# A change to a kernel

A Trainium2 kernel in Tile for eight cores. Each change is traced through the code before it is run; then its result is given, and at the end why.

## The inputs

From the reference program:

~~~python
D_MODEL = 1024
BATCH = 1
SEQ = 512
DEPTH = 2
HEAD_DIM = 64
N_HEADS = D_MODEL // HEAD_DIM
N_MIXERS = 2
N_RWKV = (DEPTH + 1) // 2
N_FOX = DEPTH // 2
RWKV_DECAY_LORA = 64
RWKV_AAA_LORA = 64
RWKV_GATE_LORA = 128
GN_EPS = 64e-5
Q_BLOCK = 128
N_EXPERTS = 16
N_GROUPS = 4
EXPERTS_PER_GROUP = N_EXPERTS // N_GROUPS
TOP_K = 2
D_EXPERT = 512
EXPERT_BLOCK = 128
LN_EPS = 1e-5
ALPHA = (2 * DEPTH) ** 0.25
BETA = (8 * DEPTH) ** -0.25
kernel_name = "hybrid_rwkv7_fox_sharedrouter_moe_deepnorm"
_drawn_inputs = setup_float32
def setup_float32(seed: int = 0) -> dict:
    key = jax.random.key(0)
    ks = jax.random.split(key, 32)
    D, H, N, L_A, L_B = D_MODEL, N_HEADS, HEAD_DIM, N_RWKV, N_FOX
    nrm = lambda i, shape, sc: jax.random.normal(ks[i], shape, jnp.float32) * sc
    unif = lambda i, shape: jax.random.uniform(ks[i], shape, jnp.float32)
    inv = D ** -0.5
    v_cols = jnp.concatenate([jnp.ones((2 * D,)), jnp.full((D,), BETA), jnp.ones((H,))]).astype(jnp.float32)
    return {
        "x": nrm(0, (BATCH, SEQ, D), 1.0),
        "rw_mix": unif(1, (L_A, 6, D)),
        "rw_wr": nrm(2, (L_A, D, D), inv),
        "rw_wk": nrm(3, (L_A, D, D), inv),
        "rw_wv": nrm(4, (L_A, D, D), inv * BETA),
        "rw_wo": nrm(5, (L_A, D, D), inv * BETA),
        "rw_w0": -6.0 + 5.0 * unif(6, (L_A, D)),
        "rw_w1": nrm(7, (L_A, D, RWKV_DECAY_LORA), inv),
        "rw_w2": nrm(8, (L_A, RWKV_DECAY_LORA, D), 0.1 * RWKV_DECAY_LORA ** -0.5),
        "rw_a0": nrm(9, (L_A, D), 0.1),
        "rw_a1": nrm(10, (L_A, D, RWKV_AAA_LORA), inv),
        "rw_a2": nrm(11, (L_A, RWKV_AAA_LORA, D), 0.1 * RWKV_AAA_LORA ** -0.5),
        "rw_g1": nrm(12, (L_A, D, RWKV_GATE_LORA), inv),
        "rw_g2": nrm(13, (L_A, RWKV_GATE_LORA, D), RWKV_GATE_LORA ** -0.5),
        "rw_kk": 0.85 + nrm(14, (L_A, D), 0.05),
        "rw_ka": 1.0 + nrm(15, (L_A, D), 0.05),
        "rw_rk": nrm(16, (L_A, H, N), 0.1),
        "rw_gn_g": 1.0 + nrm(17, (L_A, D), 0.02),
        "rw_gn_b": nrm(18, (L_A, D), 0.02),
        "fx_w_in": nrm(19, (L_B, D, 3 * D + H), inv) * v_cols,
        "fx_b_f": 3.0 + nrm(20, (L_B, H), 0.5),
        "fx_wo": nrm(21, (L_B, D, D), inv * BETA),
        "router_w": nrm(22, (D, N_EXPERTS), inv),
        "router_bias": nrm(23, (N_EXPERTS,), 0.01),
        "moe_w_gate": nrm(24, (DEPTH, N_EXPERTS, D, D_EXPERT), inv * BETA),
        "moe_w_up": nrm(25, (DEPTH, N_EXPERTS, D, D_EXPERT), inv * BETA),
        "moe_w_down": nrm(26, (DEPTH, N_EXPERTS, D_EXPERT, D), D_EXPERT ** -0.5 * BETA),
        "ln_g": 1.0 + nrm(27, (DEPTH, 2, D), 0.02),
        "ln_b": nrm(28, (DEPTH, 2, D), 0.02),
    }
def setup_float32(seed=0):
    import zlib
    import numpy as np
    out = dict(_drawn_inputs(seed))
    spreads = {}
    factors = {'rw_w1': 8.0,
     'rw_w2': 8.0,
     'rw_a0': 5.776,
     'rw_a1': 6.151,
     'rw_a2': 6.462,
     'rw_kk': 5.909,
     'rw_ka': 5.362,
     'rw_rk': 2.668,
     'rw_gn_g': 71.776,
     'rw_gn_b': 69.248,
     'fx_b_f': 32.328,
     'router_bias': 16.482}
    for name, (base, spread) in spreads.items():
        noise = np.random.default_rng([zlib.crc32(name.encode()), seed]).standard_normal(out[name].shape)
        drawn = base * np.exp(spread * noise) if base else spread * noise
        out[name] = __import__('jax').numpy.asarray(drawn.astype(out[name].dtype))
    for name, factor in factors.items():
        out[name] = (out[name] * factor).astype(out[name].dtype)
    return out
def setup_inputs():
    return {k: jnp.asarray(v).astype(jnp.bfloat16) for k, v in setup_float32(0).items()}
~~~

## The kernel

This version passes the check below. Parts that the changes do not touch are left out, as marked.

~~~python
import math
from contextlib import ExitStack
import numpy as np
import ml_dtypes
from concourse import mybir
import concourse.bass as bass
from concourse.kernels.custom_comms.mesh import tile_mesh_allgather_device, tile_mesh_alltoall_device
DBG = {}
DBGON = False
BF = mybir.dt.bfloat16
F32 = mybir.dt.float32
ALU = mybir.AluOpType
ACT = mybir.ActivationFunctionType
AX = mybir.AxisListType
G8 = [list(range(8))]
ALL8 = ("core_a", "core_b", "hbm")
ALPHA = math.sqrt(2.0)
KAPPA = math.exp(-0.5)
LN_EPS = 1e-5
GN_EPS = 64e-5
def input_shard_spec():
    return {
        "rw_wr": (None, None, ALL8),
# ... lines 24 to 33 left out
        "rw_gn_g": (None, ALL8),
        "rw_gn_b": (None, ALL8),
        "fx_b_f": (None, ALL8),
    }
def _consts():
# ... lines 39 to 42 left out
    def add(name, a):
        nonlocal pos
        cols[name] = (pos, pos + a.shape[1])
        pos += a.shape[1]
# ... lines 47 to 52 left out
    add("xup", low1.T + np.eye(128))
    add("upi", up_incl)
    add("mask2", np.concatenate([up_strict, up_incl], 1))
# ... lines 56 to 58 left out
    add("hsel", np.stack([(i < 64) * 1.0, (i >= 64) * 1.0], 1))
    blk = i[:, None] // 64 == i[None, :] // 64
    add("cent", np.eye(128) - blk / 64.0)
    add("tri64", (blk & up_incl.astype(bool)) * 1.0)
    add("ntri64", (blk & up_incl.astype(bool)) * -1.0)
    add("ones64", blk * 1.0)
    add("c65", (i[:, None] % 64 == 0) * np.full((1, 8), 65.0))
    add("iota", np.broadcast_to(np.arange(1, 65)[None, :], (128, 64)))
# ... lines 67 to 70 left out
def _eye():
    return np.concatenate([np.eye(128), np.stack([np.arange(128) < 64, np.arange(128) >= 64], 1) * 1.0, np.tile(np.arange(8)[None, :] > 0, (128, 1)) * 1.0], 1).astype(ml_dtypes.bfloat16)
# ... lines 73 to 78 left out
def kernel(tc, ins, outs):
    nc = tc.nc
    V, S, P, T, SP = nc.vector, nc.scalar, nc.gpsimd, nc.tensor, nc.sync
    out = outs[0]
    mm = T.matmul
    with tc.sbuf_pool(name="w", bufs=1) as wp, ExitStack() as es:
        def sb(shape, dt, name):
# ... lines 86 to 97 stand in the diff
            d = nc.dram_tensor("dbg_" + name, list(shape), dt)
            SP.dma_start(out=d[tuple(slice(None) for _ in shape)], in_=tile_[:])
            DBG["dbg_" + name] = 1
        es.enter_context(tc.manual_schedule(engines={mybir.EngineType.SP}))
        cnp, cc = _consts()
        cdram = nc.inline_tensor(cnp, name="cbf")
        c32dram = nc.inline_tensor(_consts32(), name="cf32")
        e0dram = nc.inline_tensor(_eye(), name="ceye")
        C = sb([128, cnp.shape[1]], BF, "C")
        C32 = sb([128, 384], F32, "C32")
        E0 = sb([128, 138], BF, "E0")
        def c_(name):
            a, b = cc[name]
            return C[:, a:b]
        eye = E0[:, 0:128]
        hsel = E0[:, 128:130]
# ... lines 114 to 116 left out
        S.dma_start(out=xo_n[:], in_=ins["x"][0, bass.ds(pid_a * 64, 64), :])
        S.dma_start(out=xp_n[:], in_=ins["x"][0, bass.ds((pid_a * 64 + 511) & 511, 1), :])
        tc.keep_in_program_order(S.preload_act_table_set("exp_and_others"))
        SP.dma_start(out=E0[:], in_=e0dram[:, :])
        mix = sr([128, 6, 8], BF, "mix")
        SP.dma_start(out=mix[:], in_=ins["rw_mix"][0].rearrange("j (p k) -> p j k", p=128))
        w1 = sr([128, 8, 64], BF, "w1")
        a1 = sr([128, 8, 64], BF, "a1")
        g1 = sr([128, 8, 128], BF, "g1")
        SP.dma_start(out=w1[:], in_=ins["rw_w1"][0].rearrange("(p k) n -> p k n", p=128))
        SP.dma_start(out=a1[:], in_=ins["rw_a1"][0].rearrange("(p k) n -> p k n", p=128))
        SP.dma_start(out=g1[:], in_=ins["rw_g1"][0].rearrange("(p k) n -> p k n", p=128))
        wk = sr([128, 8, 128], BF, "wk")
        wr = sr([128, 8, 128], BF, "wr")
        wv = sr([128, 8, 128], BF, "wv")
# ... lines 132 to 138 stand in the diff
        wa2 = sr([128, 128], BF, "wa2")
        SP.dma_start(out=wa2[0:64, :], in_=ins["rw_w2"][0])
# ... lines 141 to 146 stand in the diff
        P.memset(zero[:], 0.0)
        gneps = sr([128, 1], F32, "gneps")
        P.memset(gneps[:], GN_EPS)
        rst = sr([128, 4, 129], F32, "rst")
        P.memset(rst[:], 1.0)
# ... lines 152 to 165 stand in the diff
        def n4(t):
            return t.rearrange("p (n t) -> p n t", n=4)
        def b4(ap):
            return ap.unsqueeze(1).broadcast_to([128, 4, 128])
        def warm(n):
            pw = ps([128, 512], F32, "warm")
            for _ in range(n):
                mm(pw[:], lhsT=eye, rhs=zl[2, 0][:].rearrange("p n t -> p (n t)"), start=True, stop=True)
        def mixed(wt, j, n, name, eng):
            w_b = sr([128, 8, n], BF, name)
            eng.tensor_tensor(out=w_b[:], in0=wt[:], in1=mix[:, j, :].unsqueeze(2).broadcast_to([128, 8, n]), op=ALU.mult)
            return w_b
        w1b = mixed(w1, 1, 64, "w1b", V)
        zl = {}
        for b in (2, 4, 8, 16, 32, 64):
            for h in range(2):
                zl[b, h] = sr([128, 4, 128], BF, "zl%d%d" % (b, h))
        def zl_fill(bs):
# ... lines 184 to 199 stand in the diff
        xx = sr([128, 8, 64], BF, "xx")
# ... lines 201 to 206 stand in the diff
        lora = ((pl[0:64, :], w1, w1b), (pl[64:128, :], a1, a1b), (pl2[:], g1, g1b))
        for o, w_, wb_ in lora:
            for k in range(8):
                mm(o, lhsT=w_[:, k, :], rhs=xown[:, k, :], start=k == 0, stop=False, skip_group_check=True)
        for o, w_, wb_ in lora:
            for k in range(8):
                mm(o, lhsT=wb_[:, k, :], rhs=xx[:, k, :], start=False, stop=k == 7, skip_group_check=True)
        warm(3)
        lo_m = sr([128, 2, 64], BF, "lo_m")
        lo_t = sr([128, 64], F32, "lo_t")
# ... lines 217 to 246 stand in the diff
            SP.dma_start(out=xres[64 * h : 64 * h + 64, :], in_=ins["x"][0, bass.ds(pid_sp * 64, 64), 512 * h : 512 * h + 512])
        SP.dma_start(out=C32[:], in_=c32dram[:, :])
        gT = sb([128, 2, 2, 8], BF, "gT")
        for j, n in enumerate(("ln_g", "ln_b")):
            for l in range(2):
                SP.dma_start(out=gT[:, j, l, :].rearrange("p (h q) -> p h q", h=4), in_=ins[n][l, 0].rearrange("(h p q) -> p h q", h=4, q=2))
        rw = sb([128, 8, 16], BF, "rw")
        SP.dma_start(out=rw[:].rearrange("p (h q) n -> p h (q n)", h=4), in_=ins["router_w"].rearrange("(h p q) n -> p h (q n)", h=4, q=2))
        wo = sb([128, 8, 1024], BF, "wo")
        SP.dma_start(out=wo[:], in_=ins["rw_wo"][0].rearrange("(k p) n -> p k n", p=128))
        lnp = sb([128, 2, 4, 512], BF, "lnp")
        for j, n in enumerate(("ln_g", "ln_b")):
            for h in range(2):
                src = ins[n].rearrange("(o i) j f -> o (i j) f", o=1)[:, :, 512 * h : 512 * h + 512]
                SP.dma_start(out=lnp[64 * h : 64 * h + 64, j, :, :], in_=src.broadcast_to([64, 4, 512]))
        rb = sb([128, 16], BF, "rb")
        SP.dma_start(out=rb[:], in_=ins["router_bias"].rearrange("(o n) -> o n", o=1).broadcast_to([128, 16]))
# ... lines 264 to 270 left out
        def load_moe(l):
            for e in range(2):
                i = 2 * l + e
                for t, n in ((wg, "moe_w_gate"), (wu, "moe_w_up"), (wd, "moe_w_down")):
                    src = ins[n][l, bass.ds(pid_sp + 8 * e, 1)].rearrange("o (k p) n -> p (o k) n", p=128)
                    SP.dma_start(out=t[i][:], in_=src)
        load_moe(0)
        wqk = sb([128, 8, 386], BF, "wqk")
        for j in range(3):
            SP.dma_start(out=wqk[:, :, 128 * j : 128 * j + 128], in_=ins["fx_w_in"][0, :, bass.ds(pid_sp * 128 + 1024 * j, 128)].rearrange("(k p) n -> p k n", p=128))
        SP.dma_start(out=wqk[:, :, 384:386], in_=ins["fx_w_in"][0, :, bass.ds(pid_sp * 2 + 3072, 2)].rearrange("(k p) n -> p k n", p=128))
# ... lines 282 to 297 stand in the diff
            def one(k):
                mm(p_[:], lhsT=wts[0][:, k, :], rhs=xa[:, :, k, :], start=k == 0, stop=False, skip_group_check=True)
            def two(k):
                mm(p_[:, 1:449].rearrange("p (r t) -> p r t", t=64), lhsT=wts[1][:, k, :], rhs=xa[:, 0:7, k, :], start=False, stop=False, skip_group_check=True)
                mm(p_[:, 449:512], lhsT=wts[1][:, k, :], rhs=xa[:, 7, k, 0:63], start=False, stop=k == 7, skip_group_check=True)
            todo = [(one, k) for k in range(8)] + [(two, k) for k in range(8)]
# ... lines 304 to 307 left out
            return p_, go
        kps, kgo = proj(wk_, "kps")
        kgo(8)
        wps = ps([128, 8, 64], F32, "wps")
        mm(wps[:], lhsT=wa2[0:64, :], rhs=lo_a[0:64, :, 0, :], start=True, stop=True)
        aps = ps([128, 8, 64], F32, "aps")
        mm(aps[:], lhsT=wa2[64:128, :], rhs=lo_a[64:128, :, 0, :], start=True, stop=True)
        kgo(8)
        thw = sr([128, 512], F32, "thw")
        S.activation(out=thw[:], in_=wps[:].rearrange("p r t -> p (r t)"), func=ACT.Tanh, bias=pf[:, 0:1], scale=0.5)
        tha = sr([128, 512], BF, "tha")
        S.activation(out=tha[:], in_=aps[:].rearrange("p r t -> p (r t)"), func=ACT.Tanh, bias=pf[:, 1:2], scale=0.5)
        V.tensor_scalar(out=sg[:, :, 1:129], in0=thw[:].rearrange("p (n t) -> p n t", n=4), scalar1=0.5, scalar2=0.5, op0=ALU.mult, op1=ALU.add)
        cum = sr([128, 4, 129], F32, "cum")
        V.tensor_tensor_scan(out=cum[:].rearrange("p n t -> p (n t)"), data0=rst[:].rearrange("p n t -> p (n t)"), data1=sg[:].rearrange("p n t -> p (n t)"), initial=0.0, op0=ALU.mult, op1=ALU.add)
        cm = sr([128, 4, 129], F32, "cm")
        V.tensor_tensor(out=cm[:], in0=cum[:], in1=cum[:, :, 64:65].broadcast_to([128, 4, 129]), op=ALU.subtract)
        kkr = sr([128, 4, 128], BF, "kkr")
        S.activation(out=kkr[:], in_=n4(kps[:]), func=ACT.Copy, scale=pf[:, 2:3])
        Pe = sr([128, 4, 129], BF, "Pe")
# ... lines 328 to 340 stand in the diff
        ssp = ps([128, 4, 2], F32, "ssp")
        for n in range(4):
            mm(ssp[:, n, :], lhsT=sq[:, 128 * n : 128 * n + 128], rhs=hsel, start=True, stop=True)
        r2 = sr([128, 4, 2], F32, "r2")
        V.tensor_scalar(out=r2[:], in0=ssp[:], scalar1=1e-24, scalar2=None, op0=ALU.max)
# ... lines 346 to 355 stand in the diff
        for n in range(4):
# ... lines 357 to 363 stand in the diff
            p1 = ps([128, 4, 128], F32, "p1")
            for n in range(4):
                mm(p1[:, n, :], lhsT=bT[hs, n, :], rhs=KR[hs, n, 0, :], start=True, stop=True)
            nit = sr([128, 4, 128], BF, "nit%d" % h)
            xt = sr([128, 4, 128], BF, "xt%d" % h)
            V.tensor_tensor(out=nit[:], in0=p1[:], in1=b4(c_("nups")), op=ALU.mult)
# ... lines 370 to 430 stand in the diff
        def gram_q_ev(h):
            raw = sr([128, 4, 128], BF, "rawq%d" % h)
# ... lines 433 to 487 stand in the diff
                for n in range(3):
                    mm(p_[hs, n, :], lhsT=ktok[:, n, hs], rhs=vc[:, n, hs], start=False, stop=True, skip_group_check=True)
# ... lines 490 to 510 stand in the diff
                return t[:].rearrange("p m (c two b) -> p m c two b", two=2, b=b)[:, :, :, par, :]
            def cb_(t):
                return t[:].rearrange("p m (c b) -> p m c b", b=b)
            lv = c_("lv%d" % b).rearrange("p (c b) -> p c b", b=b).unsqueeze(1).broadcast_to([128, 4, 64 // b, b])
            pzs = []
            for h in range(2):
                pz = ps([128, 4, 64], F32, "pz")
                for m in range(4):
                    mm(pz[:, m, :], lhsT=NIT[h][:, m, :], rhs=ev(X[h], 0)[:, m], start=True, stop=True)
# ... lines 520 to 526 stand in the diff
                if b < 64:
                    px = ps([128, 4, 64], F32, "px")
                    for m in range(4):
                        mm(px[:, m, :], lhsT=XT[h][:, m, :], rhs=ev(Z, 0)[:, m], start=True, stop=True)
# ... lines 531 to 554 stand in the diff
        pe = ps([128, 4, 128], F32, "pe")
        for h in range(2):
            hs = slice(64 * h, 64 * h + 64)
            for n in range(3):
                mm(pcs[hs, n, :], lhsT=btok[:, n, hs], rhs=NW[h][:, n, 0:64], start=False, stop=True, skip_group_check=True)
            for n in (1, 2):
                mm(pa[hs, n - 1, :], lhsT=NW[h][:, n, 64:128], rhs=btok[:, n, hs], start=True, stop=True)
# ... lines 562 to 565 left out
        for h in range(2):
            for n in range(4):
                mm(yp[:, h, n, :], lhsT=QT[h][:, n, :], rhs=NW[h][:, n, 0:64], start=False, stop=True, skip_group_check=True)
        Cs = sr([128, 3, 64], F32, "Cs")
        ST = sr([128, 3, 64], BF, "ST")
        V.tensor_scalar(out=ST[:, 0, :], in0=pcs[:, 0, :], scalar1=dsc[:, 0:1], scalar2=None, op0=ALU.mult)
        AT = sr([128, 2, 64], BF, "AT")
        V.tensor_tensor(out=AT[:], in0=pa[:], in1=eyeh[:].unsqueeze(1).broadcast_to([128, 2, 64]), op=ALU.add)
        V.tensor_tensor(out=Cs[:, 1:3], in0=pcs[:, 1:3], in1=dsc[:, 1:3].unsqueeze(2).broadcast_to([128, 2, 64]), op=ALU.mult)
        ET = sr([128, 4, 128], BF, "ET")
        def et(a, b):
            V.tensor_tensor(out=ET[:, a:b], in0=pe[:, a:b], in1=KR[:, a:b, 1, :], op=ALU.add)
        def state(n):
            pst = ps([128, 64], F32, "pst")
            for h in range(2):
                hs = slice(64 * h, 64 * h + 64)
                mm(pst[hs, :], lhsT=AT[hs, n - 1, :], rhs=ST[hs, n - 1, :], start=True, stop=True, skip_group_check=True)
            V.scalar_tensor_tensor(out=ST[:, n, :], in0=pst[:], scalar=dsc[:, n : n + 1], in1=Cs[:, n, :], op0=ALU.mult, op1=ALU.add)
        def y_last(n):
            for h in range(2):
                hs = slice(64 * h, 64 * h + 64)
                mm(yp[:, h, n, :], lhsT=ET[hs, n, :], rhs=ST[hs, n - 1, :], start=False, stop=True, skip_group_check=True)
        ysend = sr([128, 8, 64], BF, "ysend")
        ss = [sr([128, 2, 2], F32, "ss%d" % p) for p in range(2)]
        yt = [sr([128, 2, 2, 64], BF, "yt%d" % p) for p in range(2)]
        def y_stats(p):
# ... lines 592 to 608 stand in the diff
        state(2)
        et(2, 4)
        y_stats(0)
        y_last(2)
        y_last(3)
# ... lines 614 to 620 stand in the diff
        cw = sb([128, 2, 2, 16], F32, "cw")
        V.tensor_tensor(out=gw[:].rearrange("p a b k n -> p (a b) k n"), in0=rw[:].unsqueeze(1).broadcast_to([128, 4, 8, 16]), in1=gT[:].rearrange("p a b k -> p (a b) k").unsqueeze(3).broadcast_to([128, 4, 8, 16]), op=ALU.mult)
        pw = ps([128, 2, 2, 16], F32, "pw")
        for a in range(2):
            for l in range(2):
                for k in range(8):
                    mm(pw[:, a, l, :], lhsT=c_("ones"), rhs=gw[:, a, l, k, :], start=k == 0, stop=k == 7)
        S.copy(out=cw[:], in_=pw[:])
        ms_cm.__exit__(None, None, None)
        pp_cm.__exit__(None, None, None)
        pools.append(es.enter_context(tc.psum_pool(name="ps", bufs=8)))
        zpp = []
        for pc in range(2):
            zp = ps([128, 256], F32, "zp")
            for k in range(8):
                for h in range(2):
                    c0 = 512 * h + 256 * pc
                    mm(zp[64 * h : 64 * h + 64, :], lhsT=yrecv[:, k, :], rhs=wo[:, k, c0 : c0 + 256], start=k == 0, stop=k == 7, skip_group_check=True)
            zpp.append(zp)
        rp_cm.__exit__(None, None, None)
        lp = es.enter_context(tc.sbuf_pool(name="l", bufs=1))
        t2 = es.enter_context(tc.sbuf_pool(name="t2", bufs=2))
        def sl_(shape, dt, name):
            return lp.tile(shape, dt, name=name)
# ... lines 645 to 651 left out
        V.tensor_scalar(out=rb5[:], in0=rb[:], scalar1=0.5, scalar2=None, op0=ALU.add)
# ... lines 653 to 656 left out
        iota = c_("iota")
        def wo_stage(recv, w_):
            zps = []
            for pc in range(2):
                zp = ps([128, 256], F32, "zp")
                for k in range(8):
                    for h in range(2):
                        c0 = 512 * h + 256 * pc
                        mm(zp[64 * h : 64 * h + 64, :], lhsT=recv[:, k, :], rhs=w_[:, k, c0 : c0 + 256], start=k == 0, stop=k == 7, skip_group_check=True)
                zps.append(zp)
            return zps
        def to_T(src, dst, pc, strided=False):
            pt = ps([128, 2, 128], BF, "pt")
            for jj in range(2):
                j = 2 * pc + jj
                T.transpose(out=pt[:, jj, :], in_=src[:, 256 * pc + jj : 256 * pc + 256 : 2] if strided else src[:, 128 * j : 128 * j + 128], identity=eye)
            S.copy(out=dst[:].rearrange("p (h j) t -> p j h t", h=2)[:, 2 * pc : 2 * pc + 2], in_=pt[:].rearrange("p j (h t) -> p j h t", h=2))
        def layer_norm(zps, res, ln, route=False, last=False):
            z = t2.tile([128, 512], F32, name="z")
            s6 = t2.tile([128, 2, 6], F32, name="s6")
            zT = t2.tile([128, 8, 64], BF, name="zT", bufs=1)
            zb = t2.tile([128, 512], BF, name="zb", bufs=1)
            for pc in range(2):
# ... lines 680 to 682 left out
                if route:
                    S.copy(out=zb[:, cs], in_=z[:, cs])
# ... lines 685 to 693 left out
            V.scalar_tensor_tensor(out=vr[:, 0:1], in0=mu[:, 0:1], scalar=mu[:, 0:1], in1=mu[:, 1:2], op0=ALU.mult, op1=ALU.subtract)
            V.tensor_scalar(out=vr[:, 0:1], in0=vr[:, 0:1], scalar1=-1.0, scalar2=LN_EPS, op0=ALU.mult, op1=ALU.add)
            P.tensor_tensor(out=vr[:, 0:1], in0=vr[:, 0:1], in1=nhalf[:, 0:1], op=ALU.pow)
            logits = None
            if route:
                l = ln // 2
                pr = ps([128, 16], F32, "pr")
                for k in (0, 1, 4, 5, 2, 3, 6, 7):
                    for c in range(2):
                        mm(pr[64 * c : 64 * c + 64, :], lhsT=zT[:, k, :], rhs=gw[:, 0, l, k, :], start=k == 0, stop=k == 7, skip_group_check=True)
                logits = t2.tile([128, 16], F32, name="logits")
                V.scalar_tensor_tensor(out=logits[:], in0=cw[:, 0, l, :], scalar=mu[:, 0:1], in1=pr[:], op0=ALU.mult, op1=ALU.subtract, reverse1=True)
            hn = z
            V.scalar_tensor_tensor(out=hn[:], in0=z[:], scalar=mu[:, 0:1], in1=lnp[:, 0, ln, :], op0=ALU.subtract, op1=ALU.mult)
# ... lines 708 to 718 left out
        def route(logits):
            th = t2.tile([128, 16], F32, name="rth")
            S.activation(out=th[:], in_=logits[:], func=ACT.Tanh, scale=0.5)
# ... lines 722 to 727 left out
            m_ = t2.tile([128, 4, 4], F32, name="m_")
            V.tensor_tensor(out=m_[:, 0, :], in0=hi[:, :, 0], in1=hi[:, :, 1], op=ALU.max)
# ... lines 730 to 760 left out
        def moe(l, ln, zps, res, after):
            hb, residual, logits = layer_norm(zps, res, ln, route=True)
            ga = t2.tile([128, 8, 40], BF, name="ga")
            with tc.collective(replica_groups=G8, shared_outs=[hall[:], ga[:]], sems=2) as cc_:
                cc_.remote_dma_broadcast_einops(hall[:], hb[:], remote_sem=cc_.sems[0], repeat="R p f -> S p R f")
                pay = route(logits)
                cc_.remote_dma_broadcast_einops(ga[:], pay[:].rearrange("p c f -> p (c f)"), remote_sem=cc_.sems[1], repeat="R p f -> S p R f")
                cc_.wait_inc(cc_.sems[0], 16, acquire=[hall[:]])
                cc_.wait_inc(cc_.sems[1], 16, acquire=[ga[:]])
# ... lines 770 to 772 left out
            pt = ps([128, 4, 64], BF, "pt")
# ... lines 774 to 831 left out
            with tc.collective(replica_groups=G8, shared_outs=[big[0][:]], sems=2) as cc_:
                for pc in range(2):
# ... lines 834 to 848 left out
                    cc_.remote_dma_broadcast_einops(precv[pc].rearrange("p q f -> p (q f)"), psend[pc].rearrange("p q f -> p (q f)"), remote_sem=cc_.sems[pc], rearrange="R (S t) f -> S (R t) f")
                for pc in range(2):
                    cc_.wait_inc(cc_.sems[pc], 16, acquire=[precv[pc]])
# ... lines 852 to 877 left out
        for half in range(2):
            p_ = ps([128, 2, 130], F32, "p_")
# ... lines 880 to 886 left out
        for j, dst in ((0, qT), (1, kTt)):
            p_ = ps([128, 8, 64], F32, "p_")
# ... lines 889 to 895 left out
        V.scalar_tensor_tensor(out=ua[:].rearrange("p a b -> p (a b)"), in0=uf[:].rearrange("p a b -> p (a b)"), scalar=-1.0, in1=uf[:].rearrange("p a b -> p (a b)"), op0=ALU.mult, op1=ALU.max)
        S.activation(out=ua[:], in_=ua[:], func=ACT.Exp, scale=-1.0)
        S.activation(out=ua[:], in_=ua[:], func=ACT.Ln, bias=1.0)
        lf = sl_([128, 4, 2], F32, "lf")
        V.scalar_tensor_tensor(out=lf[:], in0=uf[:], scalar=0.0, in1=ua[:], op0=ALU.min, op1=ALU.subtract)
# ... lines 901 to 911 left out
        V.tensor_scalar(out=car[:].rearrange("p a n h -> p (a n h)"), in0=pcar[:].rearrange("p a m -> p (a m)"), scalar1=-1.0, scalar2=None, op0=ALU.mult)
# ... lines 913 to 932 left out
        for n in range(4):
            N = 512 - 128 * n
            pT = []
            for h in range(2):
# ... lines 937 to 941 left out
                p_ = t2.tile([128, 512], BF, name="pT%d" % h, tag=("th", "sl")[h])
# ... lines 943 to 951 left out
        V.reciprocal(out=rden[:], in_=pd_[:])
        osend = sl_([128, 8, 64], BF, "osend")
        V.tensor_tensor(out=osend[:].rearrange("p s t -> p (s t)"), in0=po_[:], in1=rden[:], op=ALU.mult)
# ... lines 955 to 962 left out
        for h in range(2):
            dst = out[0].rearrange("(r t) f -> t r f", r=8)[:, :, 512 * h : 512 * h + 512]
            (SP if h else S).dma_start(out=dst, in_=oall[64 * h : 64 * h + 64, :, :])
~~~

## The check

Each version is built for the chip and then run in the instruction-level simulator with its race detector on. The run must end, and the outputs must be finite and agree with the reference within bounds. A version can fail by a data race, a semaphore race, a deadlock, NaN or inf, wrong values, a read of memory that it has not written, or a refusal by the build. The simulator fills memory that was never written with NaN and refuses most reads of bytes that still belong to an earlier tile. Tile gives a tile its slot at its first write; tiles of one tag take their slots in the order in which the code first writes them, while other ready work may be reordered; a deadlock over slots is found when the kernel is built.

## Change 1, to the kernel above

~~~diff
--- before.py
+++ after.py
@@ -86,12 +86,12 @@
             return wp.tile(shape, dt, name=name)
         rp_cm = tc.sbuf_pool(name="r", bufs=1)
         rp = rp_cm.__enter__()
-        pp_cm = tc.psum_pool(name="pr", bufs=6)
+        pp_cm = tc.psum_pool(name="pr", bufs=8)
         pools = [pp_cm.__enter__()]
         def sr(shape, dt, name):
             return rp.tile(shape, dt, name=name)
-        def ps(shape, dt=F32, name="ps"):
-            return pools[-1].tile(shape, dt, name=name, tag="ps")
+        def ps(shape, dt=F32, name="ps", tag="ps"):
+            return pools[-1].tile(shape, dt, name=name, tag=tag, bufs=2 if tag == "fl" else None)
         def dbg(name, tile_, shape, dt):
             if not DBGON:
                 return
@@ -132,7 +132,6 @@
         def wload(t, n):
             SP.dma_start(out=t[:], in_=ins[n][0].rearrange("(p k) n -> p k n", p=128))
         wload(wk, "rw_wk")
-        wload(wr, "rw_wr")
         pk = sr([128, 8], BF, "pk")
         for j, n in enumerate(("rw_w0", "rw_a0", "rw_kk", "rw_ka")):
             SP.dma_start(out=pk[:, j : j + 1], in_=ins[n].rearrange("o c -> c o"))
@@ -141,6 +140,8 @@
         SP.dma_start(out=wa2[64:128, :], in_=ins["rw_a2"][0])
         lo_a = sr([128, 8, 2, 64], BF, "lo_a")
         xown = sr([128, 8, 64], BF, "xown")
+        ms_cm = tc.manual_schedule()
+        ms_cm.__enter__()
         nhalf = sb([128, 8], F32, "nhalf")
         P.memset(nhalf[:], -0.5)
         zero = sr([128, 128], BF, "zero")
@@ -152,14 +153,9 @@
         P.memset(rst[:, :, 0:1], 0.0)
         sg = sr([128, 4, 129], F32, "sg")
         P.memset(sg[:, :, 0:1], 0.0)
-        ET_ = mybir.EngineType
-        ms_cm = tc.manual_schedule(engines={ET_.PE, ET_.DVE, ET_.Activation})
-        ms_cm.__enter__()
-        mixf = sr([128, 6, 8], F32, "mixf")
         pid_v = V.partition_id()
         flag = sr([128, 1], F32, "flag")
         V.tensor_copy(out=flag[:], in_=E0[:, bass.ds(pid_v + 130, 1)])
-        V.tensor_copy(out=mixf[:], in_=mix[:])
         eyeh = sr([128, 64], BF, "eyeh")
         V.tensor_copy(out=eyeh[0:64, :], in_=eye[0:64, 0:64])
         V.tensor_copy(out=eyeh[64:128, :], in_=eye[64:128, 64:128])
@@ -184,16 +180,27 @@
             for b in bs:
                 for h in range(2):
                     P.tensor_copy(out=zl[b, h][:], in_=b4(eye))
-        zl_fill((2,))
+        zl_fill((2, 4))
         pt = ps([128, 8, 64], BF, "pt")
         pt1 = ps([128, 8, 2], BF, "pt1")
         for k in range(8):
             T.transpose(out=pt[:, k, :], in_=xo_n[:, k::8], identity=eye[0:64, 0:64])
         V.tensor_copy(out=xown[:], in_=pt[:])
         xa = sr([128, 8, 8, 64], BF, "xa")
-        tile_mesh_allgather_device(tc, xa[:].rearrange("p r k t -> p r (k t)"), xown[:].rearrange("p k t -> p (k t)"), "R p f -> S p R f", replica_groups=G8)
+        def scaled_b(wt, j, name, how):
+            w_b = sr([128, 8, 128], BF, name + "b")
+            how.tensor_tensor(out=w_b[:], in0=wt[:], in1=mix[:, j, :].unsqueeze(2).broadcast_to([128, 8, 128]), op=ALU.mult)
+            return w_b
+        def scaled_a(wt, w_b, name):
+            w_a = sr([128, 8, 128], BF, name + "a")
+            V.tensor_tensor(out=w_a[:], in0=wt[:], in1=w_b[:], op=ALU.subtract)
+            return w_a, w_b
+        x_cm = tc.collective(replica_groups=G8, shared_outs=[xa[:], lo_a[:]], sems=2)
+        xc = x_cm.__enter__()
+        xc.remote_dma_broadcast_einops(xa[:].rearrange("p r k t -> p r (k t)"), xown[:].rearrange("p k t -> p (k t)"), remote_sem=xc.sems[0], repeat="R p f -> S p R f")
         tick0 = sr([128, 8], BF, "tick0")
         SP.dma_start(out=tick0[:], in_=xown[:, 7, 0:8])
+        wload(wr, "rw_wr")
         wload(wv, "rw_wv")
         for k in range(8):
             T.transpose(out=pt1[:, k, 0:1], in_=xp_n[:, k::8], identity=eye[0:1, 0:1])
@@ -201,6 +208,7 @@
         V.tensor_tensor(out=xx[:, :, 1:64], in0=xown[:, :, 0:63], in1=xown[:, :, 1:64], op=ALU.subtract)
         V.scalar_tensor_tensor(out=xx[:, :, 0], in0=pt1[:, :, 0], scalar=flag[:], in1=xown[:, :, 0], op0=ALU.mult, op1=ALU.subtract)
         a1b = mixed(a1, 4, 64, "a1b", P)
+        zl_fill((8,))
         g1b = mixed(g1, 5, 128, "g1b", V)
         pl = ps([128, 64], F32, "pl")
         pl2 = ps([128, 64], F32, "pl2")
@@ -217,30 +225,20 @@
         S.activation(out=lo_m[0:64, 0, :], in_=pl[0:64, :], func=ACT.Tanh)
         S.copy(out=lo_m[64:128, 0, :], in_=pl[64:128, :])
         S.activation(out=lo_t[:], in_=pl2[:], func=ACT.Tanh, scale=0.5)
-        def scaled_b(wt, j, name, how):
-            w_b = sr([128, 8, 128], BF, name + "b")
-            if how == "act":
-                for k in range(8):
-                    S.mul(out=w_b[:, k, :], in_=wt[:, k, :], mul=mixf[:, j, k : k + 1])
-            else:
-                how.tensor_tensor(out=w_b[:], in0=wt[:], in1=mix[:, j, :].unsqueeze(2).broadcast_to([128, 8, 128]), op=ALU.mult)
-            return w_b
-        def scaled_a(wt, w_b, name):
-            w_a = sr([128, 8, 128], BF, name + "a")
-            V.tensor_tensor(out=w_a[:], in0=wt[:], in1=w_b[:], op=ALU.subtract)
-            return w_a, w_b
         wkb = scaled_b(wk, 2, "swk", V)
         V.tensor_scalar(out=lo_m[:, 1, :], in0=lo_t[:], scalar1=0.5, scalar2=0.5, op0=ALU.mult, op1=ALU.add)
-        tile_mesh_allgather_device(tc, lo_a[:].rearrange("p r a t -> p r (a t)"), lo_m[:].rearrange("p a t -> p (a t)"), "R p f -> S p R f", replica_groups=G8)
+        xc.remote_dma_broadcast_einops(lo_a[:].rearrange("p r a t -> p r (a t)"), lo_m[:].rearrange("p a t -> p (a t)"), remote_sem=xc.sems[1], repeat="R p f -> S p R f")
+        xc.wait_inc(xc.sems[0], 16, acquire=[xa[:]])
+        xc.wait_inc(xc.sems[1], 16, acquire=[lo_a[:]])
+        x_cm.__exit__(None, None, None)
         tick1 = sr([128, 8], BF, "tick1")
         SP.dma_start(out=tick1[:], in_=lo_a[:, 7, 1, 0:8])
         SP.dma_start(out=C[:], in_=cdram[:, :])
         SP.dma_start(out=pk[:, 4:5], in_=ins["rw_rk"].rearrange("o h n -> (h n) o"))
         g2 = sr([128, 128], BF, "g2")
         SP.dma_start(out=g2[:], in_=ins["rw_g2"][0])
-        gnb = sr([128, 2, 128], BF, "gnb")
-        SP.dma_start(out=gnb[:, 0, :], in_=ins["rw_gn_g"][0:1, :].broadcast_to([128, 128]))
-        SP.dma_start(out=gnb[:, 1, :], in_=ins["rw_gn_b"][0:1, :].broadcast_to([128, 128]))
+        for j, n in ((5, "rw_gn_g"), (6, "rw_gn_b")):
+            SP.dma_start(out=pk[:, j : j + 1], in_=ins[n].rearrange("o c -> c o"))
         pid_sp = SP.partition_id()
         xres = sb([128, 512], BF, "xres")
         for h in range(2):
@@ -282,16 +280,14 @@
         bfb = sb([128, 2], BF, "bfb")
         SP.dma_start(out=bfb[:], in_=ins["fx_b_f"][0:1, :].broadcast_to([128, 2]))
         wk_ = scaled_a(wk, wkb, "swk")
-        wrb = scaled_b(wr, 0, "swr", "act")
         wvb = scaled_b(wv, 3, "swv", P)
-        zl_fill((4, 8, 16, 32, 64))
+        zl_fill((16, 32, 64))
         pf = sr([128, 12], F32, "pf")
         V.tensor_scalar(out=pf[:, 0:2], in0=pk[:, 0:2], scalar1=0.5, scalar2=None, op0=ALU.mult)
         V.tensor_copy(out=pf[:, 2:3], in_=pk[:, 2:3])
         V.tensor_scalar(out=pf[:, 3:4], in0=pk[:, 3:4], scalar1=0.5, scalar2=None, op0=ALU.mult)
         V.tensor_scalar(out=pf[:, 4:5], in0=pk[:, 3:4], scalar1=-0.5, scalar2=1.0, op0=ALU.mult, op1=ALU.add)
-        wr_ = scaled_a(wr, wrb, "swr")
-        rkw = sr([128, 2], BF, "rkw")
+        wr_ = scaled_a(wr, scaled_b(wr, 0, "swr", V), "swr")
         def proj(wts, name):
             p_ = ps([128, 512], F32, name)
             todo = []
@@ -328,13 +324,26 @@
         S.activation(out=Pe[:], in_=cm[:], func=ACT.Exp, scale=-KAPPA)
         Pi = sr([128, 4, 128], BF, "Pi")
         S.activation(out=Pi[:], in_=cm[:, :, 1:129], func=ACT.Exp, scale=KAPPA)
+        pm = sr([128, 4], F32, "pm")
+        pl_ = sr([128, 4], F32, "pl_")
+        dsc = sr([128, 3], F32, "dsc")
+        S.activation(out=pm[:], in_=cum[:, :, 64], func=ACT.Exp, scale=-KAPPA)
+        S.activation(out=pl_[:], in_=cm[:, :, 128], func=ACT.Exp, scale=-KAPPA)
+        S.preload_act_table_set("natural_log_exp_and_others")
+        aa = sr([128, 512], BF, "aa")
+        V.tensor_scalar(out=aa[:], in0=tha[:], scalar1=0.5, scalar2=0.5, op0=ALU.mult, op1=ALU.add)
+        t1 = sr([128, 512], BF, "t1")
+        V.tensor_scalar(out=t1[:], in0=tha[:], scalar1=pf[:, 3:4], scalar2=pf[:, 4:5], op0=ALU.mult, op1=ALU.add)
+        wv_ = scaled_a(wv, wvb, "swv")
+        kkf = kkr[:].rearrange("p n t -> p (n t)")
         sq = sr([128, 512], BF, "sq")
-        V.tensor_tensor(out=sq[:], in0=kkr[:].rearrange("p n t -> p (n t)"), in1=kkr[:].rearrange("p n t -> p (n t)"), op=ALU.mult)
+        V.tensor_tensor(out=sq[:], in0=kkf, in1=kkf, op=ALU.mult)
+        V.tensor_tensor(out=aa[:], in0=aa[:], in1=kkf, op=ALU.mult)
         rps, rgo = proj(wr_, "rps")
         rgo(4)
-        def tpose(src):
-            pt = ps([128, 4, 128], BF, "pt")
-            for n in range(4):
+        def tpose(src, tag="ps", ns=range(4)):
+            pt = ps([128, 4, 128], BF, "pt", tag)
+            for n in ns:
                 T.transpose(out=pt[:, n, :], in_=src[:, n, :], identity=eye)
             return pt
         pkt = tpose(kkr)
@@ -346,10 +355,7 @@
         V.reciprocal(out=r2[:], in_=r2[:])
         kkn = sr([128, 4, 2, 64], BF, "kkn")
         V.tensor_tensor(out=kkn[:], in0=pkt[:].rearrange("p n (h j) -> p n h j", h=2), in1=r2[:].unsqueeze(3).broadcast_to([128, 4, 2, 64]), op=ALU.mult)
-        rgo(6)
-        aa = sr([128, 512], BF, "aa")
-        V.tensor_scalar(out=aa[:], in0=tha[:], scalar1=0.5, scalar2=0.5, op0=ALU.mult, op1=ALU.add)
-        V.tensor_tensor(out=aa[:], in0=aa[:], in1=kkr[:].rearrange("p n t -> p (n t)"), op=ALU.mult)
+        rgo(4)
         bT = sr([128, 4, 128], BF, "bT")
         V.tensor_tensor(out=bT[:], in0=n4(aa[:]), in1=Pi[:], op=ALU.mult)
         pkn = ps([128, 4, 128], BF, "pt")
@@ -357,7 +363,15 @@
             T.transpose(out=pkn[:, n, :], in_=kkn[:, n].rearrange("p h j -> p (h j)"), identity=eye)
         KR = sr([128, 4, 2, 128], BF, "KR")
         V.tensor_tensor(out=KR[:, :, 0, :], in0=pkn[:], in1=Pe[:, :, 0:128], op=ALU.mult)
-        rgo(6)
+        rgo(8)
+        rsb = sr([128, 512], BF, "rsb")
+        S.copy(out=rsb[:], in_=rps[:])
+        kmod = sr([128, 512], BF, "kmod")
+        V.tensor_tensor(out=kmod[:], in0=kps[:], in1=t1[:], op=ALU.mult)
+        kT = sr([128, 4, 128], BF, "kT")
+        P.tensor_tensor(out=kT[:], in0=n4(kmod[:]), in1=Pi[:], op=ALU.mult)
+        rkm = sr([128, 512], BF, "rkm")
+        P.tensor_tensor(out=rkm[:], in0=rsb[:], in1=kmod[:], op=ALU.mult)
         NIT, X, XT = [], [], []
         for h in range(2):
             hs = slice(64 * h, 64 * h + 64)
@@ -370,61 +384,54 @@
             V.tensor_tensor(out=nit[:], in0=nit[:], in1=b4(eye), op=ALU.add)
             V.tensor_tensor(out=xt[:], in0=nit[:], in1=b4(c_("xup")), op=ALU.mult)
             NIT.append(nit), XT.append(xt)
-        wv_ = scaled_a(wv, wvb, "swv")
+            if h == 0:
+                V.tensor_tensor(out=KR[:, :, 1, :], in0=n4(rsb[:]), in1=Pe[:, :, 1:129], op=ALU.mult)
         vps, vgo = proj(wv_, "vps")
-        vgo(8)
+        vgo(10)
         for h in range(2):
             px = tpose(XT[h])
             x_ = sr([128, 4, 128], BF, "x%d" % h)
             S.copy(out=x_[:], in_=px[:])
             X.append(x_)
             if h == 0:
-                vgo(3)
-        t1 = sr([128, 512], BF, "t1")
-        V.tensor_scalar(out=t1[:], in0=tha[:], scalar1=pf[:, 3:4], scalar2=pf[:, 4:5], op0=ALU.mult, op1=ALU.add)
-        kmod = sr([128, 512], BF, "kmod")
-        V.tensor_tensor(out=kmod[:], in0=kps[:], in1=t1[:], op=ALU.mult)
-        rsb = sr([128, 512], BF, "rsb")
-        S.copy(out=rsb[:], in_=rps[:])
-        kT = sr([128, 4, 128], BF, "kT")
-        P.tensor_tensor(out=kT[:], in0=n4(kmod[:]), in1=Pi[:], op=ALU.mult)
-        rkm = sr([128, 512], BF, "rkm")
+                vgo(6)
+        vTs = sr([128, 4, 128], BF, "vTs")
+        S.copy(out=vTs[:], in_=n4(vps[:]))
+        pp_cm.__exit__(None, None, None)
+        pp_cm = tc.psum_pool(name="pi", bufs=4)
+        pools[0] = pp_cm.__enter__()
         MK = sr([128, 4, 2, 128], BF, "MK")
         GB = [[sr([128, 2, 2, 128], BF, "GB%d%d" % (h, half)) for half in range(2)] for h in range(2)]
         QT = [sr([128, 4, 128], BF, "QT%d" % h) for h in range(2)]
-        vTs = sr([128, 4, 128], BF, "vTs")
-        vtok = sr([128, 4, 128], BF, "vtok")
         vc = sr([128, 4, 128], BF, "vc")
         btok = sr([128, 4, 128], BF, "btok")
         ktok = sr([128, 4, 128], BF, "ktok")
-        pm = sr([128, 4], F32, "pm")
-        pl_ = sr([128, 4], F32, "pl_")
-        dsc = sr([128, 3], F32, "dsc")
-        gsb = sr([128, 4, 128], BF, "gsb")
-        bon = sr([128, 4, 2], F32, "bon")
-        gg = sr([128, 4, 128], BF, "gg")
-        ag = sr([128, 4, 128], BF, "ag")
+        blk = sr([128, 128], BF, "blk")
+        gT_ = sr([128, 512], BF, "gT_")
+        GT = sr([128, 512], BF, "GT")
+        bonT = sr([128, 512], BF, "bonT")
+        AT_ = sr([128, 512], BF, "AT_")
         yp = pools[0].tile([128, 2, 8, 64], F32, name="yp", tag="yp", bufs=1)
         held = {}
-        def kr1():
-            V.tensor_tensor(out=KR[:, :, 1, :], in0=n4(rsb[:]), in1=Pe[:, :, 1:129], op=ALU.mult)
-            V.tensor_scalar(out=rkw[:], in0=hsel, scalar1=pk[:, 4:5], scalar2=None, op0=ALU.mult)
-        def v_ev():
-            S.copy(out=vTs[:], in_=n4(vps[:]))
         def gram_b(h, half):
             hs = slice(64 * h, 64 * h + 64)
-            p1 = ps([128, 2, 256], F32, "p1")
+            p1 = ps([128, 2, 256], F32, "p1", "fl")
             for q in range(2):
                 n = 2 * half + q
                 mm(p1[:, q, :], lhsT=kT[hs, n, :], rhs=KR[hs, n].rearrange("p a t -> p (a t)"), start=True, stop=True)
             held["b", h, half] = p1
-        def gram_b_ev(h, half):
+        def gram_b_ev(h, half, dve=False):
+            p_ = held["b", h, half]
+            o, m_ = GB[h][half][:].rearrange("p n a t -> p n (a t)"), c_("mask2").unsqueeze(1).broadcast_to([128, 2, 256])
+            if dve:
+                V.tensor_tensor(out=o, in0=p_[:], in1=m_, op=ALU.mult)
+                return
             raw = sr([128, 2, 256], BF, "rawb%d%d" % (h, half))
-            S.copy(out=raw[:], in_=held["b", h, half][:])
-            P.tensor_tensor(out=GB[h][half][:].rearrange("p n a t -> p n (a t)"), in0=raw[:], in1=c_("mask2").unsqueeze(1).broadcast_to([128, 2, 256]), op=ALU.mult)
+            S.copy(out=raw[:], in_=p_[:])
+            P.tensor_tensor(out=o, in0=raw[:], in1=m_, op=ALU.mult)
         def gram_q(h):
             hs = slice(64 * h, 64 * h + 64)
-            p1 = ps([128, 4, 128], F32, "p1")
+            p1 = ps([128, 4, 128], F32, "p1", "fl")
             for n in range(4):
                 mm(p1[:, n, :], lhsT=bT[hs, n, :], rhs=KR[hs, n, 1, :], start=True, stop=True)
             held["q", h] = p1
@@ -433,55 +440,50 @@
             S.copy(out=raw[:], in_=held["q", h][:])
             P.tensor_tensor(out=QT[h][:], in0=raw[:], in1=b4(c_("upi")), op=ALU.mult)
         def cent():
-            p_ = ps([128, 4, 128], F32, "pvc")
+            p_ = ps([128, 4, 128], F32, "pvc", "fl")
             for n in range(4):
                 mm(p_[:, n, :], lhsT=vTs[:, n, :], rhs=c_("cent"), start=True, stop=True)
             held["cent"] = p_
         def cent_ev():
             S.copy(out=vc[:], in_=held["cent"][:])
-        def tp(name, src):
-            held[name] = tpose(src)
+        def tp(name, src, ns):
+            held[name] = tpose(src, "fl", ns)
         def tp_ev(name, dst):
-            S.copy(out=dst[:], in_=held[name][:])
+            S.copy(out=dst[:, 0:3], in_=held[name][:, 0:3])
         def mv(h):
-            p_ = ps([128, 4, 64], F32, "mvp")
+            p_ = ps([128, 4, 64], F32, "mvp", "fl")
             for n in range(4):
                 mm(p_[:, n, :], lhsT=GB[h][n // 2][:, n % 2, 0, :], rhs=vc[:, n, 64 * h : 64 * h + 64], start=True, stop=True)
             held["mv", h] = p_
         def mv_ev(h):
             S.copy(out=MK[:, :, h, 0:64], in_=held["mv", h][:])
         def k2_ev():
-            S.copy(out=MK[:, :, :, 64:128], in_=held["k2"][:].rearrange("p n (h j) -> p n h j", h=2))
+            S.copy(out=MK[:, 1:4, :, 64:128], in_=held["k2"][:, 1:4].rearrange("p n (h j) -> p n h j", h=2))
         def y_first(h):
             mm(yp[:, h, 0:4, :], lhsT=zero[:], rhs=vc[:, 0:2, :].rearrange("p n (a i) -> p (n a) i", a=2), start=True, stop=True, skip_group_check=True)
             for n in range(4):
                 mm(yp[:, h, n, :], lhsT=GB[h][n // 2][:, n % 2, 1, :], rhs=vc[:, n, 64 * h : 64 * h + 64], start=False, stop=True, skip_group_check=True)
         def gate():
-            p_ = ps([128, 4, 128], F32, "pg")
-            for n in range(4):
-                for q in range(2):
-                    mm(p_[64 * q : 64 * q + 64, n, :], lhsT=lo_a[:, 2 * n + q, 1, :], rhs=g2[:], start=True, stop=True, skip_group_check=True)
+            p_ = ps([128, 8, 64], F32, "pg", "fl")
+            mm(p_[:], lhsT=g2[:], rhs=lo_a[:, :, 1, :], start=True, stop=True)
             held["gate"] = p_
         def gate_ev():
-            S.copy(out=gsb[:], in_=held["gate"][:])
-            P.tensor_tensor(out=gg[:], in0=gsb[:], in1=b4(gnb[:, 0, :]), op=ALU.mult)
+            S.copy(out=gT_[:], in_=held["gate"][:].rearrange("p r t -> p (r t)"))
+            S.mul(out=GT[:], in_=held["gate"][:].rearrange("p r t -> p (r t)"), mul=pf[:, 5:6])
         def bonus():
-            P.tensor_tensor(out=rkm[:], in0=rsb[:], in1=kmod[:], op=ALU.mult)
-            p_ = ps([128, 4, 2], F32, "pbo")
-            for n in range(4):
-                mm(p_[:, n, :], lhsT=rkm[:, 128 * n : 128 * n + 128], rhs=rkw[:], start=True, stop=True)
+            p_ = ps([128, 512], F32, "pbo", "fl")
+            mm(p_[:], lhsT=blk[:], rhs=rkm[:], start=True, stop=True)
             held["bon"] = p_
         def bonus_ev():
-            S.copy(out=bon[:], in_=held["bon"][:])
-            P.tensor_tensor(out=ag[:].rearrange("p n (h i) -> p n h i", h=2), in0=vtok[:].rearrange("p n (h i) -> p n h i", h=2), in1=bon[:].unsqueeze(3).broadcast_to([128, 4, 2, 64]), op=ALU.mult)
-            P.tensor_tensor(out=ag[:], in0=ag[:], in1=b4(gnb[:, 1, :]), op=ALU.add)
-            P.tensor_tensor(out=ag[:], in0=ag[:], in1=gsb[:], op=ALU.mult)
-        def small_state():
-            S.activation(out=pm[:], in_=cum[:, :, 64], func=ACT.Exp, scale=-KAPPA)
-            S.activation(out=pl_[:], in_=cm[:, :, 128], func=ACT.Exp, scale=-KAPPA)
+            V.tensor_tensor(out=bonT[:], in0=held["bon"][:], in1=vTs[:].rearrange("p n t -> p (n t)"), op=ALU.mult)
+        def bonus_gate():
+            V.scalar_tensor_tensor(out=AT_[:], in0=bonT[:], scalar=pf[:, 6:7], in1=gT_[:], op0=ALU.add, op1=ALU.mult)
+        def late_params():
+            V.tensor_copy(out=pf[:, 5:7], in_=pk[:, 5:7])
+            V.tensor_scalar(out=blk[:], in0=c_("ones64"), scalar1=pk[:, 4:5], scalar2=None, op0=ALU.mult)
             V.tensor_tensor(out=dsc[:], in0=pl_[:, 0:3], in1=pm[:, 1:4], op=ALU.mult)
         def c_first():
-            p_ = ps([128, 3, 64], F32, "pcs")
+            p_ = ps([128, 3, 64], F32, "pcs", "fl")
             mm(p_[:], lhsT=zero[:], rhs=vc[:, 0:3, 0:64], start=True, stop=True, skip_group_check=True)
             for h in range(2):
                 hs = slice(64 * h, 64 * h + 64)
@@ -490,21 +492,14 @@
             held["pcs"] = p_
         def nothing():
             pass
-        pe_fill = {
-            2: [kr1, lambda: vgo(5), v_ev],
-            4: [lambda: gram_b(0, 0), lambda: gram_b(0, 1), cent],
-            8: [lambda: gram_b(1, 0), lambda: gram_b(1, 1), lambda: gram_q(0)],
-            16: [lambda: gram_q(1), lambda: tp("k2", KR[:, :, 0, :]), lambda: tp("b", bT), bonus],
-            32: [lambda: mv(0), lambda: mv(1), lambda: tp("k", kT), lambda: tp("v", vTs)],
-            64: [lambda: y_first(0), lambda: y_first(1), gate, c_first],
-        }
-        act_fill = {
-            2: [nothing, small_state],
-            4: [cent_ev, lambda: gram_b_ev(0, 0), lambda: gram_b_ev(0, 1)],
-            8: [lambda: gram_b_ev(1, 0), lambda: gram_b_ev(1, 1)],
-            16: [lambda: gram_q_ev(0), lambda: gram_q_ev(1), k2_ev, lambda: tp_ev("b", btok)],
-            32: [lambda: mv_ev(0), lambda: mv_ev(1), lambda: tp_ev("k", ktok), lambda: tp_ev("v", vtok)],
-            64: [],
+        tk, tb, tt_ = (lambda: tp("k2", KR[:, :, 0, :], (1, 2, 3))), (lambda: tp("b", bT, (0, 1, 2))), (lambda: tp("k", kT, (0, 1, 2)))
+        fill = {
+            2: ([cent, lambda: gram_b(0, 0)], [cent_ev], [lambda: gram_b_ev(0, 0)], [late_params]),
+            4: ([lambda: gram_b(0, 1), lambda: gram_b(1, 0)], [lambda: gram_b_ev(0, 1)], [], [lambda: gram_b_ev(1, 0)]),
+            8: ([lambda: gram_b(1, 1), lambda: gram_q(0)], [lambda: gram_b_ev(1, 1)], [], [lambda: gram_q_ev(0)]),
+            16: ([lambda: gram_q(1), tk, bonus], [lambda: gram_q_ev(1), k2_ev], [], [bonus_ev]),
+            32: ([tb, lambda: mv(0), lambda: mv(1), gate], [lambda: tp_ev("b", btok), lambda: mv_ev(0)], [lambda: mv_ev(1)], [gate_ev]),
+            64: ([tt_, lambda: y_first(0), lambda: y_first(1), c_first], [lambda: tp_ev("k", ktok)], [], [bonus_gate]),
         }
         for b in (2, 4, 8, 16, 32, 64):
             def ev(t, par):
@@ -520,7 +515,7 @@
                 pzs.append(pz)
             for h in range(2):
                 V.tensor_tensor(out=ev(zl[b, h], 0), in0=cb_(pzs[h]), in1=lv, op=ALU.mult)
-            for f in pe_fill[b]:
+            for f in fill[b][0]:
                 f()
             for h in range(2):
                 Z = zl[b, h]
@@ -531,24 +526,25 @@
                 py = ps([128, 4, 64], F32, "py")
                 for m in range(4):
                     mm(py[:, m, :], lhsT=Z[:, m, :], rhs=ev(XT[h], 1)[:, m], start=True, stop=True)
+                for f in fill[b][1 + h]:
+                    f()
                 if b < 64:
                     S.copy(out=ev(X[h], 0), in_=cb_(px))
                 (S.copy if b == 64 and h else V.tensor_copy)(out=ev(XT[h], 1), in_=cb_(py))
-            for f in act_fill[b]:
+            for f in fill[b][3]:
                 f()
-        gate_ev()
-        bonus_ev()
-        tc.keep_in_program_order(S.preload_act_table_set("natural_log_exp_and_others"))
         NW = []
         for h in range(2):
             pw = ps([128, 4, 128], F32, "pw")
             for n in range(4):
-                mm(pw[:, n, :], lhsT=XT[h][:, n, :], rhs=MK[:, n, h, :], start=True, stop=True)
+                mm(pw[:, n, 0 : 128 if n else 64], lhsT=XT[h][:, n, :], rhs=MK[:, n, h, 0 : 128 if n else 64], start=True, stop=True)
             nw = sr([128, 4, 128], BF, "nw%d" % h)
             if h:
-                S.mul(out=nw[:], in_=pw[:], mul=-1.0)
+                S.mul(out=nw[:, 0, 0:64], in_=pw[:, 0, 0:64], mul=-1.0)
+                S.mul(out=nw[:, 1:4], in_=pw[:, 1:4], mul=-1.0)
             else:
-                V.tensor_scalar(out=nw[:], in0=pw[:], scalar1=-1.0, scalar2=None, op0=ALU.mult)
+                V.tensor_scalar(out=nw[:, 0, 0:64], in0=pw[:, 0, 0:64], scalar1=-1.0, scalar2=None, op0=ALU.mult)
+                V.tensor_scalar(out=nw[:, 1:4], in0=pw[:, 1:4], scalar1=-1.0, scalar2=None, op0=ALU.mult)
             NW.append(nw)
         pcs = held["pcs"]
         pa = ps([128, 2, 64], F32, "pa")
@@ -592,17 +588,18 @@
             y = yp[:, :, 2 * p : 2 * p + 2, :].rearrange("p h n i -> p n h i")
             ysq = sr([128, 2, 2, 64], F32, "ysq%d" % p)
             S.activation(out=ysq[:], in_=y, func=ACT.Square)
-            V.tensor_tensor(out=yt[p][:], in0=y, in1=gg[:, 2 * p : 2 * p + 2].rearrange("p n (h i) -> p n h i", h=2), op=ALU.mult)
             V.tensor_reduce(out=ss[p][:], in_=ysq[:], axis=AX.X, op=ALU.add)
             S.activation(out=ss[p][:], in_=ss[p][:], func=ACT.Ln, scale=1.0 / 64, bias=gneps[:])
             S.activation(out=ss[p][:], in_=ss[p][:], func=ACT.Exp, scale=-0.5)
         def y_out(p):
-            V.tensor_tensor(out=yt[p][:], in0=yt[p][:], in1=ss[p][:].unsqueeze(3).broadcast_to([128, 2, 2, 64]), op=ALU.mult)
-            V.tensor_tensor(out=yt[p][:], in0=yt[p][:], in1=ag[:, 2 * p : 2 * p + 2].rearrange("p n (h i) -> p n h i", h=2), op=ALU.add)
-            pt = ps([128, 2, 128], BF, "pt")
+            y = yp[:, :, 2 * p : 2 * p + 2, :].rearrange("p h n i -> p n h i")
+            V.tensor_tensor(out=yt[p][:], in0=y, in1=ss[p][:].unsqueeze(3).broadcast_to([128, 2, 2, 64]), op=ALU.mult)
+            pt = ps([128, 256], BF, "pt")
             for q in range(2):
-                T.transpose(out=pt[:, q, :], in_=yt[p][:, q].rearrange("p h i -> p (h i)"), identity=eye)
-            S.copy(out=ysend[:, 4 * p : 4 * p + 4, :].rearrange("p s t -> p (s t)"), in_=pt[:].rearrange("p n t -> p (n t)"))
+                T.transpose(out=pt[:, 128 * q : 128 * q + 128], in_=yt[p][:, q].rearrange("p h i -> p (h i)"), identity=eye)
+            ys = ysend[:, 4 * p : 4 * p + 4, :].rearrange("p s t -> p (s t)")
+            V.tensor_tensor(out=ys, in0=pt[:], in1=GT[:, 256 * p : 256 * p + 256], op=ALU.mult)
+            V.tensor_tensor(out=ys, in0=ys, in1=AT_[:, 256 * p : 256 * p + 256], op=ALU.add)
         state(1)
         et(1, 2)
         y_last(1)
@@ -614,7 +611,7 @@
         y_stats(1)
         y_out(0)
         y_out(1)
-        tc.keep_in_program_order(S.preload_act_table_set("exp_and_others"))
+        S.preload_act_table_set("exp_and_others")
         yrecv = sr([128, 8, 64], BF, "yrecv")
         tile_mesh_alltoall_device(tc, yrecv[:], ysend[:], replica_groups=G8)
         gw = sb([128, 2, 2, 8, 16], BF, "gw")
~~~

### Trace

1. The hunks, in order.
- Pool `pr` goes from 6 to 8 buffers; `ps()` gains a `tag`, and `"fl"` has 2 slots.
- The `wr` load moves after `tick0`.
- `tc.manual_schedule()` now covers every engine and opens earlier; `mixf` goes.
- `zl_fill` is split (2,4), (8), (16,32,64).
- Two mesh allgathers become one collective `xc` with two semaphores.
- `gnb` becomes `pk[:, 5:7]`; `wrb` moves to the vector engine.
- `pm`, `pl_`, `aa`, `t1`, `wv_`, `rsb`, `kmod`, `kT`, `rkm` move earlier; the `rgo` and `vgo` counts change.
- `pr` closes after `vTs`; pool `pi` opens with 4 buffers, plus `yp` and `fl`.
- The gate and bonus become transposed: `gT_`, `GT`, `bonT`, `AT_`, `blk`.
- `pe_fill` and `act_fill` become one `fill` table of four lists per level.
- `pw`/`nw` skip columns 64:128 of chunk 0; `y_stats` and `y_out` change.

2. PSUM space. The first pool holds 8 slots of tag `ps`, each at most one bank (`[128, 512]` F32 is 2048 bytes), so 8 banks. The second: `ps` 4, `fl` 2, and `yp` `[128, 2, 8, 64]` F32 = 4096 bytes, 2 banks. The sum is 8, exactly what the Trainium skill's PSUM page gives per partition. It fits.

3. Does anything use a `pr` tile after its exit? `kps` is last read by `kmod`, `rps` by `rsb`, `vps` by `V`'s neighbour `S.copy(out=vTs[:], in_=n4(vps[:]))`, all before `pp_cm.__exit__`. The transposes `px` are copied into `x_` before it too. The later exit acts on the new `pp_cm`. Closed.

4. Projection counts. `todo` has 16 entries. `kgo` 8+8, `rgo` 4+4+8, `vgo` 10+6 (once, at `h == 0`) each give 16. The evacuation of `rps` follows `rgo(8)` and that of `vps` follows `vgo(6)`, so both groups are complete when read.

5. Collective. `xc.sems[0]` serves `xa` and `xc.sems[1]` serves `lo_a`; each has its own broadcast and its own `wait_inc(..., 16, acquire=[...])`. Two streams do not share one semaphore. The first readers, `tick1` and `proj`, follow `x_cm.__exit__`. `lo_m` is written in both halves (`lo_m[:, 0]` by the two scalar instructions, `lo_m[:, 1]` by the vector one) before the second broadcast. No race is seen here.

6. Early names. `scaled_b` reads `mix`, loaded near the top. `wr` is loaded before `scaled_b(wr, 0, "swr", V)` in the code. `pf[:, 3:5]` precedes `t1`; `tha` precedes `aa`. `pk[:, 4:7]` is loaded before `late_params` at level 2, which fills `pf[:, 5:7]` and `blk`; `blk` is first read by `bonus` at level 16, `pf[:, 5:6]` by `gate_ev` at level 32. GpSimd's new `rkm` reads `rsb` and `kmod`, both in SBUF, so no PSUM operand reaches it.

7. Do the two `fl` slots deadlock? Per level, the order of first writes is taken with the reads that free them.
- Level 2: `cent`, `gram_b(0,0)`; freed by `cent_ev`, `gram_b_ev(0,0)`.
- Level 4: `gram_b(0,1)`, `gram_b(1,0)`; both freed by the end of the level.
- Level 16 has three tiles: `gram_q(1)`, `k2`, `bonus`. The third needs `gram_q_ev(1)`, whose scalar copy waits only on `gram_q(1)` and earlier scalar work, not on later matmuls. No cycle.
- Level 32 has four: `tb`, `mv(0)`, `mv(1)`, `gate`. `mv(0)` takes the slot freed by `bonus_ev` at the end of level 16. `mv(1)` needs `tp_ev("b", btok)`; `gate` needs `mv_ev(0)`. Both are first in the scalar list for `h = 0`, before the copy of that trip's `px`. No cycle.
- Level 64: `tt_` takes the slot of `mv(1)` and `c_first` that of `gate`, freed by `gate_ev` at the end of level 32. The slots close.

8. Is each operand of the fill matmuls written first? The loop runs `for f in fill[b][0]: f()` completely, then the `h` loop runs `for f in fill[b][1 + h]: f()`, then `fill[b][3]`.
- Level 2: `cent` reads `vTs` (written). `gram_b` reads `kT` and `KR` (both halves written).
- Level 32: `mv(0)` reads `GB[0]` from `gram_b_ev(0, *)` at levels 2 and 4, and `vc` from level 2; `mv(1)` reads `GB[1]` from levels 4 and 8. Written.
- Level 64: the list is `[tt_, y_first(0), y_first(1), c_first]`, then `[lambda: tp_ev("k", ktok)]` for `h = 0`. `y_first` reads `zero`, `vc`, `GB`. Written.
- `c_first` runs `mm(p_[hs, n, :], lhsT=ktok[:, n, hs], rhs=vc[:, n, hs], ...)` for `n` in 0..2.

9. Who writes `ktok` before that? The tile is made by `ktok = sr([128, 4, 128], BF, "ktok")`, which writes nothing. Its only printed writer is `S.copy(out=dst[:, 0:3], in_=held[name][:, 0:3])` through `tp_ev("k", ktok)`, and that is called at `fill[64][1]`, in the `h = 0` trip after `py`, hence after `c_first`. `tt_` itself only transposes `kT` into the PSUM tile `held["k"]`; it leaves `ktok` alone.

In the version before, `tp_ev("k", ktok)` stood in `act_fill[32]` and `c_first` in `pe_fill[64]`, so the copy came one level earlier. Moving `tt_` and its evacuation to level 64 puts the read ahead of the write.

10. Could dependency tracking repair it? Dependencies follow the traced order: for the matmul there is no earlier writer to wait for, and the later copy is instead ordered behind the read. The new manual schedule keeps the tensor engine and the scalar engine in code order besides. The six matmuls (`h` 0..1, `n` 0..2) therefore take `ktok` before any write on every schedule. The read finds unwritten bytes.

11. Remaining places, briefly. `btok`, written at level 32, is read after the loop. `MK[:, 0, :, 64:128]` is unwritten, but `pw` for `n = 0` reads `0:64` only; `pa` uses `NW` chunks 1 and 2. The lines forming `pe` after `pa` are left out, so its chunk range cannot be checked. `bonus_gate` reads `gT_` from level 32 and `bonT` from level 16, both written. In `y_out`, `V.tensor_tensor` has one PSUM input each time (`yp`, then `pt`).

12. Weighing. Slots, banks, projection counts and the two collective semaphores close on printed lines. The `ktok` read ahead of its only write is certain on every schedule. The expected first failure is a read of memory never written. Less likely, the build itself stops on a tile read before its slot exists, or the NaN fill is what gets noticed in `pcs`.

Verdict before the run: it reads memory that it has not written, or goes out of bounds (chance of passing: 4 in 100).

### Result

The version read memory that it had not written, or went out of bounds.

~~~text
concourse.bass_interp.WorkerFailure: Worker process crashed during simulation: 1 (exit code 1), 2 (exit code 1), 3 (exit code 1), 4 (exit code 1), 5 (exit code 1), 6 (exit code 1), 7 (exit code 1), 8 (exit code 1)
Worker 1 raised RuntimeError: Attempt to read data for sbuf tensor ktok_537 (id: 109) accessed memory that's uninitialized
(The other workers' errors are in this exception's `raised`, and on stderr.)
~~~

## Trying a fix

Step 9 found this fault: the message's `ktok_537` is the tile `ktok`, read by `c_first` at level 64 ahead of `tp_ev("k", ktok)`. The repair must put that copy first; the `h = 1` list is the nearest later place and leaves slot order unchanged.

~~~diff
--- before.py
+++ after.py
@@ -500,5 +500,5 @@
             16: ([lambda: gram_q(1), tk, bonus], [lambda: gram_q_ev(1), k2_ev], [], [bonus_ev]),
             32: ([tb, lambda: mv(0), lambda: mv(1), gate], [lambda: tp_ev("b", btok), lambda: mv_ev(0)], [lambda: mv_ev(1)], [gate_ev]),
-            64: ([tt_, lambda: y_first(0), lambda: y_first(1), c_first], [lambda: tp_ev("k", ktok)], [], [bonus_gate]),
+            64: ([tt_, lambda: y_first(0), lambda: y_first(1)], [lambda: tp_ev("k", ktok)], [c_first], [bonus_gate]),
         }
         for b in (2, 4, 8, 16, 32, 64):
~~~

The `h = 0` list now writes `ktok[:, 0:3]` before `c_first` reads chunks 0 to 2. The tensor engine waits for a scalar copy that needs only earlier transposes, and `gate_ev` has freed the second `fl` slot, so no cycle forms. The bank total stays 8. What remains is a second fault that the first hid, such as a read of the unwritten half of chunk 0 in the left-out lines that form `pe`. Chance of passing: 85 in 100.

The patched version passed the check.

The pass confirms that `ktok` is written before `c_first`; the patched version was not run on a chip. It cures the fault, giving up only `c_first`'s place ahead of the `h` loop. "Nearest later place" is false: behind `tp_ev` in the `h = 0` list is nearer. "Needs only earlier transposes" omits earlier scalar work, such as `gate_ev`.

## Why change 1 failed

The deciding rule comes from the code and the check: the bytes that a matmul such as those in `c_first` takes must be written earlier in code order, for tracking here can tie a read only to a writer traced earlier. Before the change these lines were protected by `tp_ev("k", ktok)` in `act_fill[32]`, with `c_first` in `pe_fill[64]`.

On a chip. A chip would be harmed too (not run): the matmul would take whatever bytes the slot held into `pcs` and the state.

The trace in hindsight. The forecast was right, by the real cause. Step 9 decided it; step 10 rightly added that dependency tracking cannot supply a missing earlier writer.

Step 7 holds when recounted: at level 16 `gram_q(1)` and `k2` take the two slots freed by `gram_b_ev(1, 1)` and `gram_q_ev(0)` at level 8, so the third tile, `bonus`, needs `gram_q_ev(1)`. The pass of the patched version, which keeps the order of the `fl` tiles, agrees.

Step 11 is wrong in one detail: `y_out` has three `V.tensor_tensor` calls, and the last reads only SBUF, so "one PSUM input each time" should be at most one; nothing turns on it. Its open point, the chunk range of `pe`, rests on left-out lines; the patched version leaves them as they were and met no unwritten read there.

The first result settles the doubt in step 12: the build accepted the kernel, and the simulator stopped at the uninitialised read before any NaN was noticed.

To carry over. When fill work is regrouped into lists that run in sequence, list for each tile the call that writes it and the call that first reads it, and check the order both from level to level and inside each level, since a list 0 matmul cannot see a copy from list 1 of the same level.
